# A change to a kernel

A Trainium2 kernel in Tile. Each change is traced through the code before it is run; then its result is given, and at the end why.

## The inputs

From the reference program:

~~~python
D_MODEL = 1024
BATCH = 1
SEQ = 256
DEPTH = 2
N_MIXERS = 4
RMS_EPS = 1e-6
ROPE_THETA = 500000.0
ROPE_FRACTION = 4
A_HEADS = 8
A_HEAD_DIM = D_MODEL // A_HEADS
MOBA_BLOCK = 256
MOBA_TOPK = 3
MOBA_QCHUNK = 16
B_HEADS = 8
B_HEAD_DIM = D_MODEL // (2 * B_HEADS)
B_QBLOCK = 128
SUBLN_EPS = 1e-5
C_WIDTH = D_MODEL
C_BLOCKS = 8
C_BLOCK_DIM = C_WIDTH // C_BLOCKS
C_CONV = 4
LRU_C = 8.0
D_HEADS = 4
D_QK_DIM = D_MODEL // D_HEADS
D_V_DIM = 2 * D_QK_DIM
RET_CHUNK = 128
RET_THETA = 10000.0
GN_EPS = 1e-5
D_FF = 2816
FFN_CONV = 3
kernel_name = "hybrid_moba_diffattn_rglru_retention_trunk"
~~~

The reference program's inputs, by name, type and shape:

~~~text
x: float32 [1, 256, 1024]
norm_mix_g: float32 [2, 1024]
norm_ffn_g: float32 [2, 1024]
norm_final_g: float32 [1024]
a_w_in: float32 [1, 1024, 3072]
a_w_out: float32 [1, 1024, 1024]
b_w_in: float32 [1, 1024, 3072]
b_w_out: float32 [1, 1024, 1024]
b_lam_q1: float32 [1, 64]
b_lam_k1: float32 [1, 64]
b_lam_q2: float32 [1, 64]
b_lam_k2: float32 [1, 64]
b_subln_g: float32 [1, 128]
c_w_in: float32 [0, 1024, 2048]
c_conv_w: float32 [0, 4, 1024]
c_conv_b: float32 [0, 1024]
c_w_a: float32 [0, 8, 128, 128]
c_b_a: float32 [0, 8, 128]
c_w_x: float32 [0, 8, 128, 128]
c_b_x: float32 [0, 8, 128]
c_lambda: float32 [0, 1024]
c_w_out: float32 [0, 1024, 1024]
d_w_in: float32 [0, 1024, 6144]
d_gn_g: float32 [0, 2048]
d_w_out: float32 [0, 2048, 1024]
ffn_w_in: float32 [2, 1024, 5632]
ffn_conv_w: float32 [2, 3, 2816]
ffn_conv_b: float32 [2, 2816]
ffn_w_out: float32 [2, 2816, 1024]
~~~

## The kernel

This version passes the check below.

~~~python
import math
from contextlib import ExitStack, nullcontext
import concourse.bass as bass
import concourse.tile as tile
from concourse import mybir
from concourse._compat import with_exitstack
from concourse.masks import make_identity
F32 = mybir.dt.float32
F32R = mybir.dt.float32r
AF = mybir.ActivationFunctionType
ALU = mybir.AluOpType
PSUM = bass.MemoryType.PSUM
D = 1024
S = 256
NT = S // 128
KT = D // 128
DEPTH = 2
D_FF = 2816
NP = D_FF // 256
RMS_EPS = 1e-6
SUBLN_EPS = 1e-5
LAM_INIT = 0.8 - 0.6 * math.exp(-0.3)
NEG = -1e30
CH = 2048
PER_LAYER = 16 + 3 * NP
ROT = (16, 8)
PRE = 15
PRE2 = 3
@with_exitstack
def tile_trunk(
    ctx: ExitStack,
    tc: tile.TileContext,
    x: bass.AP,
    wts: bass.AP,
    gains: bass.AP,
    conv: bass.AP,
    lams: bass.AP,
    subln: bass.AP,
    rope: bass.AP,
    out: bass.AP,
):
    nc = tc.nc
    const = ctx.enter_context(tc.tile_pool(name="const", bufs=1))
    wpool = ctx.enter_context(tc.tile_pool(name="wpool", bufs=5))
    work = ctx.enter_context(tc.tile_pool(name="work", bufs=2))
    psum = ctx.enter_context(tc.tile_pool(name="psum", bufs=4, space=PSUM))
    def acc():
        return psum.tile([128, 512], F32, name="acc")
    def wk():
        return psum.tile([128, 512], F32, name="wk")
    def arena(shape, dt=F32):
        t = work.tile([128, 1024], F32, name="arena", bufs=10)
        n = 1
        for s in shape:
            n *= s
        t = t[:, :n]
        if dt != F32:
            t = t.bitcast(dt)
        letters = "abcd"[:len(shape)]
        pat = f"p ({' '.join(letters)}) -> p {' '.join(letters)}"
        return t.rearrange(pat, **{c: s for c, s in zip(letters[:-1], shape[:-1])})
    h = [const.tile([128, D], F32, name=f"h{t}") for t in range(NT)]
    g_tiles = {}
    def load_x(t, i):
        c = slice(i * 512, (i + 1) * 512)
        nc.sync.dma_start(h[t][:, c], x[t * 128:(t + 1) * 128, c])
    def load_gain(i):
        row = work.tile([128, D], F32, name="junk", bufs=1)[0:1]
        nc.sync.dma_start(row, gains[i:i + 1, :])
        g_tiles[i] = work.tile([128, D], F32, name="gain", bufs=1)
        nc.gpsimd.partition_broadcast(g_tiles[i], row)
    cm05 = const.tile([128, 4], F32, name="cm05")
    nc.gpsimd.memset(cm05, -0.5)
    warm = const.tile([128, 4], F32, name="warm")
    nc.scalar.activation(warm, cm05, AF.Exp)
    ident = const.tile([128, 128], F32, name="ident")
    make_identity(nc, ident)
    load_gain(0)
    load_x(0, 0)
    raws, WH, WL = {}, {}, {}
    n_chunks = DEPTH * PER_LAYER
    state = {"dma": 0, "split": 0}
    def dma_upto(n):
        while state["dma"] <= min(n, n_chunks - 1):
            c = state["dma"]
            r = wpool.tile([128, CH], F32, name="raw", bufs=3)
            if c == 0:
                for i in range(4):
                    nc.sync.dma_start(r[:, i * 512:(i + 1) * 512], wts[c, :, i * 512:(i + 1) * 512])
                    if i == 1:
                        load_x(1, 0)
            elif c == 1:
                for i in range(2):
                    load_x(i, 1)
                    nc.sync.dma_start(r[:, i * 1024:(i + 1) * 1024], wts[c, :, i * 1024:(i + 1) * 1024])
            else:
                nc.sync.dma_start(r, wts[c])
            raws[c] = r
            state["dma"] += 1
    behind = {}
    def after(engine):
        return tc.issue_after(behind[engine].ins) if engine in behind else nullcontext()
    def split_upto(n):
        while state["split"] < min(n, 2 * n_chunks):
            c, i = divmod(state["split"], 2)
            if i == 0:
                dma_upto(c)
                WH[c] = wpool.tile([128, CH], F32R, name="wh")
                WL[c] = wpool.tile([128, CH], F32R, name="wl")
            w = 512 if c == 0 else 1024
            for s in range(i * 1024, (i + 1) * 1024, w):
                s = slice(s, s + w)
                r = raws[c][:, s]
                with after("act"):
                    nc.scalar.copy(WH[c][:, s], r)
                with after("dve"):
                    nc.vector.tensor_tensor(WL[c][:, s], r, WH[c][:, s].bitcast(F32), op=ALU.subtract)
            state["split"] += 1
            if i == 1:
                raws.pop(c)
                dma_upto(c + 3)
    def pump(c):
        return [(2, lambda: split_upto(2 * c + 1)), (14, lambda: split_upto(2 * c + 2))]
    dma_upto(1)
    mask = const.tile([128, 384], F32, name="mask")
    nc.gpsimd.memset(mask, 0.0)
    for s in (0, 256):
        nc.gpsimd.affine_select(out=mask[:, s:s + 128], in_=mask[:, s:s + 128],
                                compare_op=ALU.is_ge, fill=NEG, base=0,
                                pattern=[[-1, 128]], channel_multiplier=1)
    rope_t = const.tile([128, 192], F32, name="rope")
    nc.sync.dma_start(rope_t, rope)
    conv_t = const.tile([128, DEPTH, 2 * NP, 4], F32, name="conv")
    nc.sync.dma_start(conv_t, conv)
    sub_t = const.tile([128, 1], F32, name="sub")
    nc.sync.dma_start(sub_t, subln)
    lam_t = const.tile([128, 4, 64], F32, name="lamv")
    nc.sync.dma_start(lam_t, bass.AP(tensor=lams.tensor, offset=lams.offset,
                                       ap=[[0, 128], [64, 4], [1, 64]]))
    nlam = const.tile([128, 1], F32, name="nlam")
    gs = const.tile([128, 1], F32, name="gs")
    def lam_setup():
        lp = work.tile([128, 64], F32, name="lp", bufs=1)
        ls = work.tile([128, 2], F32, name="ls", bufs=1)
        for i in range(2):
            nc.vector.tensor_tensor(lp, lam_t[:, 2 * i], lam_t[:, 2 * i + 1], op=ALU.mult)
            nc.vector.reduce_sum(ls[:, i:i + 1], lp, axis=mybir.AxisListType.X)
        le = work.tile([128, 2], F32, name="le", bufs=1)
        nc.scalar.activation(le, ls, AF.Exp)
        nc.vector.scalar_tensor_tensor(nlam, le[:, 1:2], -LAM_INIT, le[:, 0:1],
                                       op0=ALU.add, op1=ALU.subtract)
        nc.vector.tensor_scalar(gs, sub_t, 1.0 - LAM_INIT, None, op0=ALU.mult)
    xh = const.tile([128, NT, KT, 128], F32R, name="xh")
    xl = const.tile([128, NT, KT, 128], F32R, name="xl")
    st = {}
    def cols(i):
        return slice(i * 512, (i + 1) * 512)
    def start_norm(t):
        st[t] = (work.tile([128, D], F32, name="hn"), work.tile([128, 4], F32, name="st"))
    def stats(t, i):
        junk = work.tile([128, D], F32, name="junk", bufs=1)[:, cols(i)]
        return nc.scalar.activation(junk, h[t][:, cols(i)], AF.Square, scale=1.0 / 32.0,
                             accum_out=st[t][1][:, i:i + 1])
    def rstd(t):
        s = st[t][1]
        nc.vector.scalar_tensor_tensor(s[:, 2:3], s[:, 0:1], RMS_EPS, s[:, 1:2],
                                       op0=ALU.add, op1=ALU.add)
        nc.gpsimd.tensor_tensor(s[:, 3:4], s[:, 2:3], cm05[:, 0:1], op=ALU.pow)
    def times_gain(t, i, gi):
        return nc.vector.tensor_tensor(st[t][0][:, cols(i)], h[t][:, cols(i)], g_tiles[gi][:, cols(i)],
                                op=ALU.mult)
    def normalise(t, gi):
        rstd(t)
        for i in range(2):
            r = nc.vector.scalar_tensor_tensor(st[t][0][:, cols(i)], h[t][:, cols(i)], st[t][1][:, 3:4],
                                           g_tiles[gi][:, cols(i)], op0=ALU.mult, op1=ALU.mult)
        return r
    def norm_t(t, i):
        hn, _ = st[t]
        p = wk()
        for k in range(4):
            nc.tensor.transpose(p[:, k * 128:(k + 1) * 128],
                                hn[:, (4 * i + k) * 128:(4 * i + k + 1) * 128], ident)
        p = p.rearrange("p (k q) -> p k q", k=4)
        ks = slice(4 * i, 4 * i + 4)
        a = nc.scalar.copy(xh[:, t, ks], p)
        v = nc.vector.tensor_tensor(xl[:, t, ks], p, xh[:, t, ks].bitcast(F32), op=ALU.subtract)
        if t == 1 and state["split"] > 12:
            behind["act"], behind["dve"] = a, v
    def mm(o, l, r, start, stop):
        return lambda: nc.tensor.matmul(o, l, r() if callable(r) else r, start=start, stop=stop)
    def passes(n, lh, ll, rh, rl):
        return ([(k, lh, rh) for k in range(n)] + [(k, lh, rl) for k in range(n)]
                + [(k, ll, rh) for k in range(n)])
    def run(main, smalls=()):
        n = len(main)
        at = {}
        for pos, f in smalls:
            at.setdefault(min(pos, n), []).append(f)
        for i in range(n + 1):
            for f in at.get(i, []):
                f()
            if i < n:
                main[i]()
    def proj(o, c0, t):
        r = []
        for c in (c0, c0 + 1):
            for k in (0, 2):
                r += proj_part(o, c, 4 * (c - c0), k, t, c == c0 and k == 0, c > c0 and k == 2)
        return r
    def proj_part(o, c, kt, k0, t, first, last):
        r = []
        for ph in range(3):
            for k in (k0, k0 + 1):
                l = (xh, xh, xl)[ph][:, t, kt + k]
                w = (WH, WL, WH)[ph]
                r.append(mm(o, l, lambda w=w, k=k: w[c][:, k * 512:(k + 1) * 512], first and ph == 0 and k == k0,
                            last and ph == 2 and k == k0 + 1))
        return r
    def mixer(layer, base):
        hd = 128 if layer == 0 else 64
        nh = 512 // hd
        half = ROT[layer]
        scale = hd ** -0.5
        o0 = 0 if layer == 0 else 128
        cc = rope_t[:, o0:o0 + 4 * half].rearrange("p (t e) -> p t e", t=2)
        ss = rope_t[:, o0 + 4 * half:o0 + 8 * half].rearrange("p (t e) -> p t e", t=2)
        fill = {}
        tr = {}
        vs = {}
        pt = {}
        oT = {}
        rot = {}
        def evac_qk(p, kind, hf, t):
            r = st[t][1][:, 3:4]
            pv = p.rearrange("p (n e) -> p n e", n=nh)
            q = work.tile([128, nh, hd], F32, name="qsb", bufs=3)
            t1 = work.tile([128, nh, 2 * half], F32, name="rp1", bufs=1)
            t2 = work.tile([128, nh, 2 * half], F32, name="rp2", bufs=1)
            nc.vector.scalar_tensor_tensor(t1, pv[:, :, :2 * half], r,
                                           cc[:, t, None].to_broadcast([128, nh, 2 * half]),
                                           op0=ALU.mult, op1=ALU.mult)
            for i in range(2):
                a, b = slice(i * half, (i + 1) * half), slice((1 - i) * half, (2 - i) * half)
                nc.vector.scalar_tensor_tensor(t2[:, :, a], pv[:, :, b], r,
                                               ss[:, t, None, a].to_broadcast([128, nh, half]),
                                               op0=ALU.mult, op1=ALU.mult)
            nc.vector.tensor_tensor(q[:, :, :2 * half], t1, t2, op=ALU.add)
            nc.scalar.activation(q[:, :, 2 * half:], pv[:, :, 2 * half:], AF.Copy, scale=r)
            rot[kind, hf, t] = q
        def trans(kind, hf, t):
            q = rot.pop((kind, hf, t)).rearrange("p n e -> p (n e)")
            if t == 0:
                tr[kind, hf] = arena([NT, 4, 128])
            p = wk()
            for k in range(4):
                nc.tensor.transpose(p[:, k * 128:(k + 1) * 128], q[:, k * 128:(k + 1) * 128], ident)
            nc.scalar.copy(tr[kind, hf][:, t], p.rearrange("p (k q) -> p k q", k=4))
        def evac_v(p, hf, t):
            if t == 0:
                vs[hf] = arena([NT, 512])
            nc.scalar.activation(vs[hf][:, t], p, AF.Copy, scale=st[t][1][:, 3:4])
        maps = 1 if layer == 0 else 2
        probs = {}
        def scores(hh):
            hf, hl = divmod(hh, 4)
            q, k = tr["q", hf], tr["k", hf]
            es = []
            sm = work.tile([128, 4, 2 * maps], F32, name="smx", bufs=3)
            for m in range(maps):
                r = slice(m * hd, (m + 1) * hd) if maps == 2 else slice(0, 128)
                p = wk()
                for b, (tq, tk) in enumerate(((0, 0), (1, 0), (1, 1))):
                    nc.tensor.matmul(p[:, b * 128:(b + 1) * 128], q[r, tq, hl], k[r, tk, hl],
                                     start=True, stop=True)
                s = work.tile([128, 384], F32, name="sc", bufs=4)
                for tq in range(2):
                    c = slice(0, 128) if tq == 0 else slice(128, 384)
                    i = 2 * m + tq
                    nc.vector.tensor_tensor_reduce(s[:, c], p[:, c], mask[:, c], 1.0, NEG,
                                                   op0=ALU.add, op1=ALU.max,
                                                   accum_out=sm[:, 0, i:i + 1])
                es.append(s)
            nc.vector.tensor_scalar(sm[:, 1], sm[:, 0], -scale, None, op0=ALU.mult)
            for m in range(maps):
                for tq in range(2):
                    c = slice(0, 128) if tq == 0 else slice(128, 384)
                    i = 2 * m + tq
                    nc.scalar.activation(es[m][:, c], es[m][:, c], AF.Exp, bias=sm[:, 1, i:i + 1],
                                         scale=scale, accum_out=sm[:, 2, i:i + 1])
            probs[hh] = (es, sm)
        def weigh(hh):
            es, sm = probs[hh]
            nc.vector.reciprocal(sm[:, 3], sm[:, 2])
            if maps == 2:
                nc.vector.tensor_scalar(sm[:, 3, 2:4], sm[:, 3, 2:4], nlam, None, op0=ALU.mult)
            for tq in range(2):
                c = slice(0, 128) if tq == 0 else slice(128, 384)
                if maps == 1:
                    nc.vector.tensor_scalar(es[0][:, c], es[0][:, c], sm[:, 3, tq:tq + 1], None,
                                            op0=ALU.mult)
                else:
                    nc.vector.tensor_scalar(es[1][:, c], es[1][:, c], sm[:, 3, 2 + tq:3 + tq], None,
                                            op0=ALU.mult)
                    nc.vector.scalar_tensor_tensor(es[0][:, c], es[0][:, c], sm[:, 3, tq:tq + 1],
                                                   es[1][:, c], op0=ALU.mult, op1=ALU.add)
        def trans_p(hh):
            es, _ = probs.pop(hh)
            if hh % 2 == 0:
                pt[hh // 2] = arena([2, 384])
            p = wk()
            for b in range(3):
                nc.tensor.transpose(p[:, b * 128:(b + 1) * 128], es[0][:, b * 128:(b + 1) * 128], ident)
            nc.scalar.copy(pt[hh // 2][:, hh % 2], p[:, :384])
        def oT_of(hf):
            if hf not in oT:
                oT[hf] = (arena([NT, 4, 128], F32R), arena([NT, 4, 128], F32R))
            return oT[hf]
        def av_a(pair):
            hf = pair // 2
            v = vs[hf]
            p = wk()
            for j in range(2):
                hl = (2 * pair + j) % 4
                P = pt[pair][:, j]
                vv = [v[:, t, hl * 128:(hl + 1) * 128] for t in range(2)]
                o = p[:, j * 256:(j + 1) * 256]
                nc.tensor.matmul(o[:, 0:128], vv[0], P[:, 0:128], start=True, stop=True)
                nc.tensor.matmul(o[:, 128:256], vv[0], P[:, 128:256], start=True, stop=False)
                nc.tensor.matmul(o[:, 128:256], vv[1], P[:, 256:384], start=False, stop=True)
            oh, ol = oT_of(hf)
            k = (2 * pair) % 4
            pv = p.rearrange("p (j t q) -> p t j q", j=2, t=2)
            nc.scalar.copy(oh[:, :, k:k + 2], pv)
            nc.vector.tensor_tensor(ol[:, :, k:k + 2], pv, oh[:, :, k:k + 2].bitcast(F32),
                                    op=ALU.subtract)
        on = {}
        def av_b(hf, t):
            v = vs[hf]
            p = wk()
            for hl in range(4):
                P = pt[2 * hf + hl // 2][:, hl % 2]
                vv = [v[:, i, hl * 128:(hl + 1) * 128] for i in range(2)]
                o = p[:, hl * 128:(hl + 1) * 128]
                if t == 0:
                    nc.tensor.matmul(o, P[:, 0:128], vv[0], start=True, stop=True)
                else:
                    nc.tensor.matmul(o, P[:, 128:256], vv[0], start=True, stop=False)
                    nc.tensor.matmul(o, P[:, 256:384], vv[1], start=False, stop=True)
            o = work.tile([128, 4, 128], F32, name="qsb", bufs=3)
            s = work.tile([128, 3, 4], F32, name="sub")
            nc.scalar.activation(o.rearrange("p n e -> p (n e)"), p, AF.Square, scale=128 ** -0.5)
            nc.vector.reduce_sum(s[:, 0], o, axis=mybir.AxisListType.X)
            nc.vector.tensor_scalar(s[:, 1], s[:, 0], SUBLN_EPS, None, op0=ALU.add)
            nc.gpsimd.tensor_tensor(s[:, 2], s[:, 1], cm05, op=ALU.pow)
            nc.vector.tensor_tensor(o, p.rearrange("p (n e) -> p n e", n=4),
                                    s[:, 2, :, None].to_broadcast([128, 4, 128]), op=ALU.mult)
            on[hf, t] = o
        def trans_o(hf, t):
            o = on.pop((hf, t))
            oh, ol = oT_of(hf)
            p = wk()
            for k in range(4):
                nc.tensor.transpose(p[:, k * 128:(k + 1) * 128], o[:, k], ident)
            pv = p.rearrange("p (k q) -> p k q", k=4)
            nc.scalar.activation(oh[:, t], pv, AF.Copy, scale=gs)
            nc.vector.scalar_tensor_tensor(ol[:, t], pv, gs, oh[:, t].bitcast(F32),
                                           op0=ALU.mult, op1=ALU.subtract)
        def ev(time, f, *a):
            sl = int(time)
            fill.setdefault(sl, []).append((int((time - sl) * 24), lambda: f(*a)))
        for i, kind in enumerate("qk"):
            for hf in range(2):
                for t in range(2):
                    ev(4 * hf + 2 * i + t + 1.7, trans, kind, hf, t)
        starts = ((5.05, 5.55, 6.05, 6.55, 9.05, 9.5, 10.0, 10.5) if layer == 0 else
                  (5.05, 6.0, 7.0, 8.0, 9.05, 9.7, 10.4, 11.05))
        for hh, s in enumerate(starts):
            ev(s, scores, hh)
            ev(s + 0.46, weigh, hh)
            ev(s + 0.92, trans_p, hh)
        if layer == 0:
            for i, s in enumerate((10.6, 11.0, 12.3, 12.6)):
                ev(s, av_a, i)
        else:
            for t in range(2):
                ev(10.35 + 0.3 * t, av_b, 0, t)
                ev(11.25 + 0.3 * t, trans_o, 0, t)
                ev(12.35 + 0.3 * t, av_b, 1, t)
                ev(13.25 + 0.3 * t, trans_o, 1, t)
        order = [("q", 0), ("k", 0), ("q", 1), ("k", 1), ("v", 0), ("v", 1)]
        slot = 0
        def evac(p, kind, hf, t):
            return lambda: evac_v(p, hf, t) if kind == "v" else evac_qk(p, kind, hf, t)
        if layer == 0:
            ps = [acc(), acc()]
            main = []
            for c, k, t in ((0, 0, 0), (0, 2, 0), (0, 0, 1), (0, 2, 1),
                            (1, 0, 0), (1, 0, 1), (1, 2, 0), (1, 2, 1)):
                main += proj_part(ps[t], c, 4 * c, k, t, c == 0 and k == 0, c == 1 and k == 2)
            sm = [(1, lambda: times_gain(1, 0, 0)), (2, lambda: split_upto(2)),
                  (5, lambda: times_gain(0, 1, 0)), (6, lambda: norm_t(1, 0)),
                  (9, lambda: times_gain(1, 1, 0)), (12, lambda: split_upto(3)),
                  (13, lambda: norm_t(0, 1)), (20, lambda: norm_t(1, 1)), (21, lambda: split_upto(4))]
            for t in range(2):
                sm += [(28, lambda t=t: stats(t, 0)), (28, lambda t=t: stats(t, 1)),
                       (32, lambda t=t: rstd(t))]
            sm += [(35, lambda: split_upto(5)), (40, lambda: split_upto(6)), (42, evac(ps[0], "q", 0, 0))]
            fill.setdefault(2, []).extend((2, f) for p, f in fill.get(1, []))
            run(main, sm)
            lam_setup()
            fixed.__exit__(None, None, None)
            load_gain(1)
            fill.setdefault(2, []).insert(0, (0, evac(ps[1], "q", 0, 1)))
        for i, (kind, hf) in enumerate(order):
            for t in range(2):
                if layer or slot > 1:
                    if slot == 0:
                        sm = [(2, lambda: norm_t(1, 0)), (2, lambda: norm_t(1, 1))]
                    else:
                        sm = fill.get(slot, [])
                    p = acc()
                    if layer == 0 and slot < 6:
                        for at, n in {2: ((2, 7), (12, 8)), 3: ((2, 9), (12, 10)),
                                      4: ((2, 11), (8, 12), (14, 13), (20, 14)),
                                      5: ((2, 15), (8, 16), (14, 17), (20, 18))}[slot]:
                            sm.append((at, lambda n=n: split_upto(n)))
                    else:
                        sm = pump(base + 2 * i + 3 + t) + sm
                    run(proj(p, base + 2 * i, t), sm)
                    if slot == 0:
                        load_gain(2 * layer + 1)
                    fill.setdefault(slot + 1, []).insert(0, (0, evac(p, kind, hf, t)))
                slot += 1
        b = base + 12
        po = {}
        def part(hf, t, n, lo):
            oh, ol = oT[lo]
            c = b + 2 * lo + n
            r = []
            for ph in range(3):
                for k in range(4):
                    r.append(mm(po[t, n], (oh, oh, ol)[ph][:, t, k],
                                (WH, WL, WH)[ph][c][:, k * 512:(k + 1) * 512],
                                lo == 0 and ph == 0 and k == 0, lo == 1 and ph == 2 and k == 3))
            return r
        for n in range(2):
            for t in range(2):
                po[t, n] = acc()
            run(part(0, 0, n, 0) + part(0, 1, n, 0), fill.get(slot, []) + pump(b + n + 4))
            slot += 1
        split_upto(2 * (b + 6) + 2)
        tail(lambda t: part(1, t, 0, 1), lambda t: part(1, t, 1, 1), po, 2 * layer + 1)
    def tail(m0, m1, po, gi):
        mix = gi == 2
        last = gi == 2 * DEPTH
        def add_h(t, n):
            if n == 0:
                start_norm(t)
            c = cols(n)
            nc.vector.tensor_tensor(h[t][:, c], po[t, n], h[t][:, c], op=ALU.add)
            if mix:
                behind["dve"] = times_gain(t, n, gi)
            behind["act"] = stats(t, n)
            if n == 1:
                if mix:
                    rstd(t)
                else:
                    behind["dve"] = normalise(t, gi)
        run(m0(0) + m1(0), [(12, lambda: add_h(0, 0))])
        add_h(0, 1)
        sm = [(12, lambda: add_h(1, 0))]
        if mix:
            sm += [(4, lambda: norm_t(0, 0)), (10, lambda: norm_t(0, 1))]
        elif not last:
            sm += [(16, lambda: norm_t(0, 0)), (20, lambda: norm_t(0, 1))]
        run(m0(1) + m1(1), sm)
        add_h(1, 1)
    def ffn(layer, base):
        gi = 2 * layer + 1
        def chunk(j, what):
            return base + 3 * j + (0, 1, 2)[what]
        G = {}
        def first_pair(t):
            p = acc()
            r = []
            for u in range(2):
                for ph in range(3):
                    for k in range(KT):
                        r.append(mm(p[:, u * 256:(u + 1) * 256], (xh, xh, xl)[ph][:, t, k],
                                    (WH, WL, WH)[ph][chunk_of[0, u]][:, k * 256:(k + 1) * 256],
                                    ph == 0 and k == 0, ph == 2 and k == KT - 1))
            return p, r
        def form_b(j, u):
            p = wk()
            c = chunk_of[j, u]
            r = []
            for b in range(2):
                for ph in range(3):
                    for k in range(KT):
                        w = (WH, WL, WH)[ph][c].rearrange("p (k b f) -> p k b f", k=KT, b=2)
                        r.append(mm(p[:, b * 256:(b + 1) * 256], w[:, k, b],
                                    (xh, xh, xl)[ph][:, :, k],
                                    ph == 0 and k == 0, ph == 2 and k == KT - 1))
            return p, r
        def post_gate(j, p):
            y = work.tile([128, 2, 256], F32, name="qsb", bufs=3)
            for b in range(2):
                cw = conv_t[:, layer, 2 * j + b]
                pb = p[:, b * 256:(b + 1) * 256]
                nc.scalar.activation(y[:, b], pb, AF.Identity, bias=cw[:, 3:4], scale=cw[:, 2:3])
                for s in (1, 2):
                    nc.vector.scalar_tensor_tensor(y[:, b, s:], pb[:, :256 - s], cw[:, 2 - s:3 - s],
                                                   y[:, b, s:], op0=ALU.mult, op1=ALU.add)
            nc.scalar.activation(y, y, AF.Silu)
            G[j] = y
        def post_up(j, p):
            y = G[j]
            nc.vector.tensor_tensor(y, y, p.rearrange("p (b q) -> p b q", b=2), op=ALU.mult)
            g = arena([2, 2, 256], F32R)
            nc.scalar.copy(g[:, 0], y)
            nc.vector.tensor_tensor(g[:, 1], y, g[:, 0].bitcast(F32), op=ALU.subtract)
            G[j] = g
        po = {}
        def outp(j, t, n):
            g = G[j]
            c = chunk_of[j, 2]
            r = []
            for ph in range(3):
                for k in range(2):
                    r.append(mm(po[t, n], g[:, (0, 0, 1)[ph], k, t * 128:(t + 1) * 128],
                                (WH, WL, WH)[ph][c][:, k * 1024 + n * 512:k * 1024 + (n + 1) * 512],
                                j == 0 and ph == 0 and k == 0, j == NP - 1 and ph == 2 and k == 1))
            return r
        seq = ffn_order()
        chunk_of = {key: base + i for i, key in enumerate(seq)}
        tok = {}
        tok[0], r = first_pair(0)
        run(r, [(36, lambda: norm_t(1, 0)), (41, lambda: norm_t(1, 1))])
        split_upto(2 * (base + 4) + 2)
        load_gain(gi + 1)
        pg = wk()
        pu = wk()
        def turn(t):
            for u, p in enumerate((pg, pu)):
                for b in range(2):
                    nc.tensor.transpose(p[:, b * 256 + t * 128:b * 256 + (t + 1) * 128],
                                        ts[t][:, u * 256 + b * 128:u * 256 + (b + 1) * 128], ident)
        ts = {}
        def evac_tok(t):
            ts[t] = work.tile([128, 512], F32, name="qsb", bufs=3)
            nc.scalar.copy(ts[t], tok[t])
        evac_tok(0)
        tok[1], r = first_pair(1)
        run(r, [(24, lambda: turn(0))])
        evac_tok(1)
        split_upto(2 * (base + 5) + 2)
        p, r = form_b(1, 0)
        def both():
            turn(1)
            post_gate(0, pg)
            post_up(0, pu)
        run(r, [(16, both)])
        post_gate(1, p)
        split_upto(2 * (base + 6) + 2)
        p, r = form_b(1, 1)
        run(r)
        post_up(1, p)
        for t in range(2):
            for n in range(2):
                po[t, n] = acc()
        for j in range(2, NP):
            for u in range(2):
                split_upto(2 * (chunk_of[j, u] + 3) + 2)
                p, r = form_b(j, u)
                run(r)
                (post_gate if u == 0 else post_up)(j, p)
                if u == 0:
                    split_upto(2 * (chunk_of[j, u] + 4) + 2)
                    r = []
                    for t in range(2):
                        for n in range(2):
                            r += outp(j - 2, t, n)
                    run(r)
        split_upto(2 * (base + len(seq) + 2) + 2)
        tail(lambda t: outp(NP - 2, t, 0) + outp(NP - 1, t, 0),
             lambda t: outp(NP - 2, t, 1) + outp(NP - 1, t, 1), po, gi + 1)
    def finish():
        for t in range(NT):
            for i in range(2):
                c = slice(i * 512, (i + 1) * 512)
                nc.sync.dma_start(out[t * 128:(t + 1) * 128, c], st[t][0][:, c])
    fixed = tc.manual_schedule()
    fixed.__enter__()
    w = wk()
    for i in range(PRE):
        nc.tensor.transpose(w[:, :128], ident, ident)
    for t in range(2):
        start_norm(t)
    times_gain(0, 0, 0)
    split_upto(1)
    norm_t(0, 0)
    for i in range(PRE2):
        nc.tensor.transpose(w[:, :128], ident, ident)
    for layer in range(DEPTH):
        base = layer * PER_LAYER
        mixer(layer, base)
        ffn(layer, base + 16)
    finish()
def ffn_order():
    seq = [(0, 0), (0, 1), (1, 0), (1, 1)]
    for j in range(2, NP):
        seq += [(j, 0), (j - 2, 2), (j, 1)]
    seq += [(NP - 2, 2), (NP - 1, 2)]
    return seq
def kernel(**inputs):
    import numpy as np
    import concourse.bacc as _bacc
    import concourse.tile as _tile
    from concourse.bass_utils import run_bass_kernel_spmd as _run
    a = {n: np.ascontiguousarray(np.asarray(v)) for n, v in inputs.items()}
    f = np.float32
    chunks = []
    def rows(w):
        return w.reshape(-1, 128, w.shape[1]).transpose(1, 0, 2)
    for layer, m in enumerate("ab"):
        w = a[f"{m}_w_in"][0]
        for part, hf in ((0, 0), (1, 0), (0, 1), (1, 1), (2, 0), (2, 1)):
            c = rows(w[:, part * D + hf * 512:part * D + (hf + 1) * 512])
            chunks += [c[:, 0:4], c[:, 4:8]]
        w = a[f"{m}_w_out"][0]
        for k in range(2):
            for n in range(2):
                chunks.append(rows(w[k * 512:(k + 1) * 512, n * 512:(n + 1) * 512]))
        wi, wo = a["ffn_w_in"][layer], a["ffn_w_out"][layer]
        for j, u in ffn_order():
            s = slice(j * 256, (j + 1) * 256)
            if u == 2:
                chunks.append(rows(wo[s]))
            else:
                chunks.append(rows(wi[:, u * D_FF:(u + 1) * D_FF][:, s]))
    wts = np.stack([c.reshape(128, CH) for c in chunks])
    gains = np.stack([a["norm_mix_g"][0], a["norm_ffn_g"][0], a["norm_mix_g"][1], a["norm_ffn_g"][1],
                      a["norm_final_g"]])
    conv = np.concatenate([a["ffn_conv_w"], a["ffn_conv_b"][:, None]], axis=1)
    conv = np.ascontiguousarray(conv.reshape(DEPTH, 4, 2 * NP, 128).transpose(3, 0, 2, 1))
    lams = np.stack([a[f"b_lam_{n}"][0] for n in ("q1", "k1", "q2", "k2")])
    subln = np.ascontiguousarray(a["b_subln_g"][0][:, None])
    tables = []
    for half in ROT:
        inv = f(500000.0) ** (-np.arange(0, 2 * half, 2, dtype=f) / f(2 * half))
        ang = np.arange(S, dtype=f)[:, None] * inv.astype(f)[None, :]
        cos = np.cos(ang.astype(np.float64)).astype(f)
        sin = np.sin(ang.astype(np.float64)).astype(f)
        for pair in ((cos, cos), (-sin, sin)):
            t = np.stack(pair, axis=1).reshape(NT, 128, 2 * half).transpose(1, 0, 2)
            tables.append(t.reshape(128, -1))
    rope = np.ascontiguousarray(np.concatenate(tables, axis=1))
    arrays = {"x": a["x"][0], "wts": wts, "gains": gains, "conv": conv, "lams": lams,
              "subln": subln, "rope": rope}
    nc = _bacc.Bacc("TRN2", target_bir_lowering=False, num_devices=1)
    feed, args = {}, []
    for name, v in arrays.items():
        v = np.ascontiguousarray(v)
        feed[f"in_{name}_dram"] = v
        args.append(nc.dram_tensor(f"in_{name}_dram", v.shape, mybir.dt.from_np(v.dtype),
                                   kind="ExternalInput").ap())
    args.append(nc.dram_tensor("out_0_dram", (S, D), F32, kind="ExternalOutput").ap())
    with _tile.TileContext(nc) as tc:
        tile_trunk(tc, *args)
    r = _run(nc, [feed], core_ids=[0])
    return np.asarray(r.results[0]["out_0_dram"]).reshape(1, S, D)
~~~

## The check

Each version is built for the chip and then run in the instruction-level simulator with its race detector on. The run must end, and the outputs must be finite and agree with the reference within bounds. A version can fail by a data race, a semaphore race, a deadlock, NaN or inf, wrong values, a read of memory that it has not written, or a refusal by the build. The simulator fills memory that was never written with NaN and refuses most reads of bytes that still belong to an earlier tile. Tile gives a tile its slot at its first write; tiles of one tag take their slots in the order in which the code first writes them, while other ready work may be reordered; a deadlock over slots is found when the kernel is built. The race detector takes semaphore waits and drains, with what follows from them, as order. Queue order serves between TensorE's matmuls and transposes, except in the row-tile case below; on another engine it does not order a compute instruction's write after an earlier compute instruction's read, whatever the distance. It also counts as data races, when nothing orders them, two engines on one PSUM bank and 32-partition quadrant, reads included; two matmuls from different row tiles of one tiling mode into one bank and quadrant; and two Pool instructions in which different Q7 cores both read or both write the same 16 partitions, the cores being counted from each operand's start partition. A wait on an engine's compute instruction covers its earlier compute instructions. Most reads of SBUF or PSUM bytes last written under another tensor's name are refused, padding included.

## Change 1, to the kernel above

~~~diff
--- before.py
+++ after.py
@@ -128,8 +128,10 @@
         nc.gpsimd.affine_select(out=mask[:, s:s + 128], in_=mask[:, s:s + 128],
                                 compare_op=ALU.is_ge, fill=NEG, base=0,
                                 pattern=[[-1, 128]], channel_multiplier=1)
-    rope_t = const.tile([128, 192], F32, name="rope")
-    nc.sync.dma_start(rope_t, rope)
+    swap = [const.tile([128, 2, S], F32, name=f"swap{i}") for i in range(2)]
+    for w in swap:
+        nc.gpsimd.memset(w, 0.0)
+    swapped = []
     conv_t = const.tile([128, DEPTH, 2 * NP, 4], F32, name="conv")
     nc.sync.dma_start(conv_t, conv)
     sub_t = const.tile([128, 1], F32, name="sub")
@@ -188,15 +190,16 @@
         if t == 1 and state["split"] > 12:
             behind["act"], behind["dve"] = a, v
     def mm(o, l, r, start, stop):
-        return lambda: nc.tensor.matmul(o, l, r() if callable(r) else r, start=start, stop=stop)
+        return lambda: nc.tensor.matmul(o, l() if callable(l) else l, r() if callable(r) else r,
+                                        start=start, stop=stop)
     def passes(n, lh, ll, rh, rl):
         return ([(k, lh, rh) for k in range(n)] + [(k, lh, rl) for k in range(n)]
                 + [(k, ll, rh) for k in range(n)])
-    def run(main, smalls=()):
+    def run(main, smalls=(), unit=1):
         n = len(main)
         at = {}
         for pos, f in smalls:
-            at.setdefault(min(pos, n), []).append(f)
+            at.setdefault(min(pos * unit, n), []).append(f)
         for i in range(n + 1):
             for f in at.get(i, []):
                 f()
@@ -219,43 +222,36 @@
         return r
     def mixer(layer, base):
         hd = 128 if layer == 0 else 64
-        nh = 512 // hd
         half = ROT[layer]
         scale = hd ** -0.5
-        o0 = 0 if layer == 0 else 128
-        cc = rope_t[:, o0:o0 + 4 * half].rearrange("p (t e) -> p t e", t=2)
-        ss = rope_t[:, o0 + 4 * half:o0 + 8 * half].rearrange("p (t e) -> p t e", t=2)
         fill = {}
         tr = {}
         vs = {}
         pt = {}
         oT = {}
-        rot = {}
-        def evac_qk(p, kind, hf, t):
-            r = st[t][1][:, 3:4]
-            pv = p.rearrange("p (n e) -> p n e", n=nh)
-            q = work.tile([128, nh, hd], F32, name="qsb", bufs=3)
-            t1 = work.tile([128, nh, 2 * half], F32, name="rp1", bufs=1)
-            t2 = work.tile([128, nh, 2 * half], F32, name="rp2", bufs=1)
-            nc.vector.scalar_tensor_tensor(t1, pv[:, :, :2 * half], r,
-                                           cc[:, t, None].to_broadcast([128, nh, 2 * half]),
-                                           op0=ALU.mult, op1=ALU.mult)
+        tab = work.tile([128, 2, S], F32, name="tab", bufs=1)
+        nc.sync.dma_start(tab, rope[layer])
+        def tables():
+            p = wk()
+            for t in range(NT):
+                nc.tensor.transpose(p[:, t * 128:(t + 1) * 128],
+                                    st[t][1][:, 3:4].to_broadcast([128, 128]), ident)
             for i in range(2):
-                a, b = slice(i * half, (i + 1) * half), slice((1 - i) * half, (2 - i) * half)
-                nc.vector.scalar_tensor_tensor(t2[:, :, a], pv[:, :, b], r,
-                                               ss[:, t, None, a].to_broadcast([128, nh, half]),
-                                               op0=ALU.mult, op1=ALU.mult)
-            nc.vector.tensor_tensor(q[:, :, :2 * half], t1, t2, op=ALU.add)
-            nc.scalar.activation(q[:, :, 2 * half:], pv[:, :, 2 * half:], AF.Copy, scale=r)
-            rot[kind, hf, t] = q
-        def trans(kind, hf, t):
-            q = rot.pop((kind, hf, t)).rearrange("p n e -> p (n e)")
-            if t == 0:
-                tr[kind, hf] = arena([NT, 4, 128])
-            p = wk()
-            for k in range(4):
-                nc.tensor.transpose(p[:, k * 128:(k + 1) * 128], q[:, k * 128:(k + 1) * 128], ident)
-            nc.scalar.copy(tr[kind, hf][:, t], p.rearrange("p (k q) -> p k q", k=4))
+                nc.vector.tensor_tensor(tab[:, i], p[:, :S], tab[:, i], op=ALU.mult)
+        def evac_qk(p, kind, hf, j):
+            if j == 0:
+                tr[kind, hf] = arena([4, S])
+            q = tr[kind, hf][:, 2 * j:2 * j + 2]
+            pv = p.rearrange("p (n q) -> p n q", n=2)
+            w = swap[len(swapped) % 2]
+            swapped.append(w)
+            for o in range(0, 128, hd):
+                for a, b in ((o, o + 32), (o + 32, o)):
+                    nc.scalar.copy(w[a:a + half], pv[b:b + half])
+            n = 128 - hd + 32 + half
+            nc.vector.tensor_tensor(q, pv, tab[:, 0, None].to_broadcast([128, 2, S]), op=ALU.mult)
+            nc.vector.tensor_tensor(w[:n], w[:n], tab[:n, 1, None].to_broadcast([n, 2, S]), op=ALU.mult)
+            nc.vector.tensor_tensor(q[:n], q[:n], w[:n], op=ALU.add)
         def evac_v(p, hf, t):
             if t == 0:
                 vs[hf] = arena([NT, 512])
@@ -271,8 +267,8 @@
                 r = slice(m * hd, (m + 1) * hd) if maps == 2 else slice(0, 128)
                 p = wk()
                 for b, (tq, tk) in enumerate(((0, 0), (1, 0), (1, 1))):
-                    nc.tensor.matmul(p[:, b * 128:(b + 1) * 128], q[r, tq, hl], k[r, tk, hl],
-                                     start=True, stop=True)
+                    nc.tensor.matmul(p[:, b * 128:(b + 1) * 128], q[r, hl, tq * 128:(tq + 1) * 128],
+                                     k[r, hl, tk * 128:(tk + 1) * 128], start=True, stop=True)
                 s = work.tile([128, 384], F32, name="sc", bufs=4)
                 for tq in range(2):
                     c = slice(0, 128) if tq == 0 else slice(128, 384)
@@ -369,68 +365,82 @@
         def ev(time, f, *a):
             sl = int(time)
             fill.setdefault(sl, []).append((int((time - sl) * 24), lambda: f(*a)))
-        for i, kind in enumerate("qk"):
-            for hf in range(2):
-                for t in range(2):
-                    ev(4 * hf + 2 * i + t + 1.7, trans, kind, hf, t)
-        starts = ((5.05, 5.55, 6.05, 6.55, 9.05, 9.5, 10.0, 10.5) if layer == 0 else
-                  (5.05, 6.0, 7.0, 8.0, 9.05, 9.7, 10.4, 11.05))
+        starts = ((5.6, 5.95, 6.6, 6.95, 9.5, 9.85, 10.6, 10.95) if layer == 0 else
+                  (5.5, 6.3, 7.1, 7.9, 9.5, 9.9, 10.5, 10.9))
         for hh, s in enumerate(starts):
             ev(s, scores, hh)
             ev(s + 0.46, weigh, hh)
             ev(s + 0.92, trans_p, hh)
         if layer == 0:
-            for i, s in enumerate((10.6, 11.0, 12.3, 12.6)):
+            for i, s in enumerate((7.5, 8.5, 12.3, 12.6)):
                 ev(s, av_a, i)
         else:
             for t in range(2):
-                ev(10.35 + 0.3 * t, av_b, 0, t)
-                ev(11.25 + 0.3 * t, trans_o, 0, t)
+                ev(9.0 + 0.3 * t, av_b, 0, t)
+                ev(10.0 + 0.3 * t, trans_o, 0, t)
                 ev(12.35 + 0.3 * t, av_b, 1, t)
                 ev(13.25 + 0.3 * t, trans_o, 1, t)
-        order = [("q", 0), ("k", 0), ("q", 1), ("k", 1), ("v", 0), ("v", 1)]
+        def form_b(o, c0, hl):
+            r = []
+            for c in (c0, c0 + 1):
+                for ph in range(3):
+                    for k in range(4):
+                        w = (WH, WL, WH)[ph]
+                        r.append(mm(o, lambda w=w, c=c, k=k: w[c][:, k * 512 + hl * 128:
+                                                                 k * 512 + (hl + 1) * 128],
+                                    (xh, xh, xl)[ph][:, :, 4 * (c - c0) + k],
+                                    c == c0 and ph == 0 and k == 0, c > c0 and ph == 2 and k == 3))
+            return r
+        def later(f, *a):
+            fill.setdefault(slot + 1, []).insert(0, (0, lambda: f(*a)))
         slot = 0
-        def evac(p, kind, hf, t):
-            return lambda: evac_v(p, hf, t) if kind == "v" else evac_qk(p, kind, hf, t)
-        if layer == 0:
-            ps = [acc(), acc()]
-            main = []
-            for c, k, t in ((0, 0, 0), (0, 2, 0), (0, 0, 1), (0, 2, 1),
-                            (1, 0, 0), (1, 0, 1), (1, 2, 0), (1, 2, 1)):
-                main += proj_part(ps[t], c, 4 * c, k, t, c == 0 and k == 0, c == 1 and k == 2)
-            sm = [(1, lambda: times_gain(1, 0, 0)), (2, lambda: split_upto(2)),
-                  (5, lambda: times_gain(0, 1, 0)), (6, lambda: norm_t(1, 0)),
-                  (9, lambda: times_gain(1, 1, 0)), (12, lambda: split_upto(3)),
-                  (13, lambda: norm_t(0, 1)), (20, lambda: norm_t(1, 1)), (21, lambda: split_upto(4))]
+        for i, (kind, hf) in enumerate((("v", 0), ("q", 0), ("k", 0), ("q", 1), ("k", 1), ("v", 1))):
+            if layer == 0 and i == 0:
+                ps = [acc(), acc()]
+                main = []
+                for c, k, t in ((0, 0, 0), (0, 2, 0), (0, 0, 1), (0, 2, 1),
+                                (1, 0, 0), (1, 0, 1), (1, 2, 0), (1, 2, 1)):
+                    main += proj_part(ps[t], c, 4 * c, k, t, c == 0 and k == 0, c == 1 and k == 2)
+                sm = [(1, lambda: times_gain(1, 0, 0)), (2, lambda: split_upto(2)),
+                      (5, lambda: times_gain(0, 1, 0)), (6, lambda: norm_t(1, 0)),
+                      (9, lambda: times_gain(1, 1, 0)), (12, lambda: split_upto(3)),
+                      (13, lambda: norm_t(0, 1)), (20, lambda: norm_t(1, 1)), (21, lambda: split_upto(4))]
+                for t in range(2):
+                    sm += [(28, lambda t=t: stats(t, 0)), (28, lambda t=t: stats(t, 1)),
+                           (32, lambda t=t: rstd(t))]
+                sm += [(35, lambda: split_upto(5)), (40, lambda: split_upto(6)),
+                       (42, lambda: evac_v(ps[0], 0, 0)), (44, tables)]
+                run(main, sm)
+                lam_setup()
+                fixed.__exit__(None, None, None)
+                slot = 1
+                load_gain(1)
+                later(evac_v, ps[1], 0, 1)
+                slot = 2
+                continue
             for t in range(2):
-                sm += [(28, lambda t=t: stats(t, 0)), (28, lambda t=t: stats(t, 1)),
-                       (32, lambda t=t: rstd(t))]
-            sm += [(35, lambda: split_upto(5)), (40, lambda: split_upto(6)), (42, evac(ps[0], "q", 0, 0))]
-            fill.setdefault(2, []).extend((2, f) for p, f in fill.get(1, []))
-            run(main, sm)
-            lam_setup()
-            fixed.__exit__(None, None, None)
-            load_gain(1)
-            fill.setdefault(2, []).insert(0, (0, evac(ps[1], "q", 0, 1)))
-        for i, (kind, hf) in enumerate(order):
-            for t in range(2):
-                if layer or slot > 1:
-                    if slot == 0:
-                        sm = [(2, lambda: norm_t(1, 0)), (2, lambda: norm_t(1, 1))]
-                    else:
-                        sm = fill.get(slot, [])
-                    p = acc()
-                    if layer == 0 and slot < 6:
-                        for at, n in {2: ((2, 7), (12, 8)), 3: ((2, 9), (12, 10)),
-                                      4: ((2, 11), (8, 12), (14, 13), (20, 14)),
-                                      5: ((2, 15), (8, 16), (14, 17), (20, 18))}[slot]:
-                            sm.append((at, lambda n=n: split_upto(n)))
-                    else:
-                        sm = pump(base + 2 * i + 3 + t) + sm
+                sm = fill.get(slot, [])
+                if slot == 0:
+                    sm = [(2, lambda: norm_t(1, 0)), (2, lambda: norm_t(1, 1))]
+                if slot == 1:
+                    sm.append((2, tables))
+                p = acc()
+                if layer == 0 and slot < 6:
+                    for at, n in {2: ((2, 7), (12, 8)), 3: ((2, 9), (12, 10)),
+                                  4: ((2, 11), (8, 12), (14, 13), (20, 14)),
+                                  5: ((2, 15), (8, 16), (14, 17), (20, 18))}[slot]:
+                        sm.append((at, lambda n=n: split_upto(n)))
+                else:
+                    sm = pump(base + 2 * i + 3 + t) + sm
+                if kind == "v":
                     run(proj(p, base + 2 * i, t), sm)
                     if slot == 0:
                         load_gain(2 * layer + 1)
-                    fill.setdefault(slot + 1, []).insert(0, (0, evac(p, kind, hf, t)))
+                    later(evac_v, p, hf, t)
+                else:
+                    run(form_b(p[:, :S], base + 2 * i, 2 * t) + form_b(p[:, S:], base + 2 * i, 2 * t + 1),
+                        sm, unit=2)
+                    later(evac_qk, p, kind, hf, t)
                 slot += 1
         b = base + 12
         po = {}
@@ -624,9 +634,14 @@
     def rows(w):
         return w.reshape(-1, 128, w.shape[1]).transpose(1, 0, 2)
     for layer, m in enumerate("ab"):
+        half = ROT[layer]
+        perm = np.concatenate([np.arange(half), np.arange(2 * half, 32 + half),
+                               np.arange(half, 2 * half), np.arange(32 + half, 8 * half)])
+        perm = (np.arange(0, 512, 8 * half)[:, None] + perm).reshape(-1)
         w = a[f"{m}_w_in"][0]
-        for part, hf in ((0, 0), (1, 0), (0, 1), (1, 1), (2, 0), (2, 1)):
-            c = rows(w[:, part * D + hf * 512:part * D + (hf + 1) * 512])
+        for part, hf in ((2, 0), (0, 0), (1, 0), (0, 1), (1, 1), (2, 1)):
+            c = w[:, part * D + hf * 512:part * D + (hf + 1) * 512]
+            c = rows(c if part == 2 else c[:, perm])
             chunks += [c[:, 0:4], c[:, 4:8]]
         w = a[f"{m}_w_out"][0]
         for k in range(2):
@@ -646,16 +661,17 @@
     conv = np.ascontiguousarray(conv.reshape(DEPTH, 4, 2 * NP, 128).transpose(3, 0, 2, 1))
     lams = np.stack([a[f"b_lam_{n}"][0] for n in ("q1", "k1", "q2", "k2")])
     subln = np.ascontiguousarray(a["b_subln_g"][0][:, None])
-    tables = []
-    for half in ROT:
+    rope = np.zeros((DEPTH, 128, 2, S), f)
+    rope[:, :, 0] = 1
+    for layer, half in enumerate(ROT):
         inv = f(500000.0) ** (-np.arange(0, 2 * half, 2, dtype=f) / f(2 * half))
         ang = np.arange(S, dtype=f)[:, None] * inv.astype(f)[None, :]
-        cos = np.cos(ang.astype(np.float64)).astype(f)
-        sin = np.sin(ang.astype(np.float64)).astype(f)
-        for pair in ((cos, cos), (-sin, sin)):
-            t = np.stack(pair, axis=1).reshape(NT, 128, 2 * half).transpose(1, 0, 2)
-            tables.append(t.reshape(128, -1))
-    rope = np.ascontiguousarray(np.concatenate(tables, axis=1))
+        cos = np.cos(ang.astype(np.float64)).astype(f).T
+        sin = np.sin(ang.astype(np.float64)).astype(f).T
+        for o in range(0, 128, 8 * half):
+            for at, s in ((o, -sin), (o + 32, sin)):
+                rope[layer, at:at + half, 0] = cos
+                rope[layer, at:at + half, 1] = s
     arrays = {"x": a["x"][0], "wts": wts, "gains": gains, "conv": conv, "lams": lams,
               "subln": subln, "rope": rope}
     nc = _bacc.Bacc("TRN2", target_bir_lowering=False, num_devices=1)
~~~

### Trace

1. The hunks in the diff's order.
 - Constants: `rope_t` goes. Two `swap` tiles [128, 2, 256] come in, zeroed on Pool.
 - `mm` now also accepts a callable left operand. `run` gets `unit`, which multiplies the filler positions.
 - `mixer` head: tags `rp1`, `rp2` and the function `trans` go. Tag `tab` (bufs=1), `tables()` and a transposed-layout `evac_qk` come in, writing `tr[kind, hf]` as [4, 256].
 - `scores`: q is indexed `[r, hl, tq * 128:...]` and k `[r, hl, tk * 128:...]`.
 - Event times change, a mixer `form_b` and `later` are new, and the projection order becomes v0, q0, k0, q1, k1, v1.
 - Host: weight columns are permuted, chunks reordered, and `rope` becomes [2, 128, 2, 256].

2. Space. Does the growth overflow SBUF?
 - const: h 8192, xh and xl 16384, swap 4096, ident 512, mask 1536, conv 704, lam 1024, small tiles about 160 with padding. Sum 32608.
 - wpool: raw 24576, wh and wl 81920. Sum 106496.
 - work: arena 40960, junk 4096, gain 4096, hn 8192, qsb 6144, sc 6144, tab 2048, small tiles about 800. Sum about 72480.
 - The total is about 211580, against about 208 KiB usable as the Trainium skill's SBUF page gives it. It fits, narrowly.

3. `tables`. Each transpose takes `st[t][1][:, 3:4]` broadcast to [128, 128], so output row p, column q holds rstd of token q. Both halves of `tab` are multiplied by it. Layer 0 runs it at 44, after `rstd` at 32. Layer 1 runs it in slot 1, after `rstd(1)` in the previous tail. The first `evac_qk` comes in slot 3. Each `tensor_tensor` has one PSUM input, which is legal. Closed by `(44, tables)` and `sm.append((2, tables))`.

4. Rope rows. Does `w[:n]` hold unwritten or wrong rows?
 - Layer 0: half 16, n = 48. The copies write rows 0-15 from 32-47 and rows 32-47 from 0-15. Rows 16-31 are the memset zeros.
 - Layer 1: half 8, n = 104. Copies start at 0, 32, 64 and 96. Rows 8-15 keep finite layer 0 values, but the sine table is zero there, and rows 64 and up were memset.
 - The signs are -sin at `o` and +sin at `o + 32`. `perm` for half 16 is 0-15, 32-47, 16-31, 48-127, which puts the pair partner at row 32. For half 8 it is 0-7, 16-39, 8-15, 40-63, with the partner at 32 too. Closed by `rope[layer, at:at + half, 1] = s`.

5. Layout and heads. Heads 0 and 1 score at 5.6 and 5.95. They need hl 0 and 1 of k0, evacuated with j=0 at the start of slot 5. Heads 2 and 3 score at 6.6, after j=1 at slot 6. In layer 1 heads 0 and 1 are at 5.5 and 6.3, and heads 2 and 3 at 7.1 and 7.9. Closed by `later(evac_qk, p, kind, hf, t)`.

6. PSUM groups. `p[:, :S]` completes its 24 matmuls before `p[:, S:]` starts in the same bank. The second start clears written-bits only of a finished group, and the data stays, as the Trainium skill's PSUM page states. Closed.

7. Weight readiness for the new matmul order. `run(..., unit=2)` has 48 matmuls. Are all columns of a chunk split before they are read?
 - The layer 0 opening ends with `(40, lambda: split_upto(6))`, so split steps 0-5 are done: chunks 0, 1 and 2.
 - Slot 2 is i=1, kind q, with c0 = 2, reading chunks 2 and 3. Its fillers are `2: ((2, 7), (12, 8))`. With `min(pos * unit, n)` they land before matmul 4 and matmul 24.
 - At 4, `split_upto(7)` runs step 6: chunk 3, i=0. It allocates `WH[3]` and `WL[3]` and writes columns 0-1023 only.
 - `form_b` for hl=0: matmuls 0-11 use chunk 2, 12-23 use chunk 3. The loop is `for ph in range(3): for k in range(4)`, so matmul 12 is k=0, 13 is k=1, and 14 is k=2.
 - Matmul 14 reads `w[c][:, k * 512 + hl * 128: ...]`, that is `WH[3][:, 1024:1152]`. Matmul 15 reads 1536:1664. Matmuls 18 and 19 read the same columns of `WL[3]`.
 - Step 7, which writes columns 1024-2047, is issued only before matmul 24.

8. Can anything write those columns earlier? `fill[2]` holds only `evac_v`. `lam_setup` and `load_gain` do not split. `WH[3]` exists as a key from matmul 4, so no key error stops the build. Tile derives dependencies from program order, so the later write is put behind the read. The read does not wait for it.
 - The old `proj` took k0=0 of chunk 3 at matmuls 12-17 and k0=2 from 18, with `split_upto(8)` at 12. The halves were in time there. The new order visits all four k in each phase, and this is what breaks it.

9. What do the bytes hold? Tags `wh` and `wl` have five slots each. Chunk 3 is the fourth tile and takes a slot that nothing used before. Columns 1024-1151 have therefore never been written. The read is of unwritten memory, and the fill there would be NaN.

10. Slot 4 repeats it. Chunks 4 and 5 are read and fillers `(2, 11), (8, 12)` land at 4 and 16. Matmul 14 reads k=2 of chunk 5 before step 11 runs at 16. Slots 6 to 11, and slots 0 to 11 of layer 1, use `pump(base + 2 * i + 3 + t)`, which stays ahead. For slot 6, slot 5 has already reached `split_upto(18)`, so chunks 6 and 7 are complete.

11. Arena and wh slots. By slot 8 of layer 0 the arena has had vs0, q0, k0, pt0, q1, pt1, oh and ol, eight tiles for ten slots, and k1 is the ninth. vs0, q0 and k0 are free before pt2 and vs1. For wh, chunk c needs c-5 released, which has happened in every slot. No slot deadlock is found.

12. Weighing. The slot 2 read of `WH[3][:, 1024:1152]` at matmul 14 precedes its only write on every schedule, and it comes before the slot 4 repeat. The forecast is a failure by a read of memory never written. The less likely label is NaN, should the fill be noticed only as it propagates.

Verdict before the run: it reads memory that it has not written, or goes out of bounds (chance of passing: 3 in 100).

### Result

The version read memory that it had not written, or went out of bounds.

~~~text
RuntimeError: Attempt to read data for sbuf tensor wh_295 (id: 50) accessed memory that's uninitialized
~~~

## Trying a fix

Step 7 found this: the uninitialized `wh_295` (id: 50) is likely `WH[3]`, read at matmul 14 before its second half is split; step 10 names the repeat. A repair can place step 7 in slot 2 and step 11 in slot 4 no later than matmul 14.

~~~diff
--- before.py
+++ after.py
@@ -427,6 +427,6 @@
                 p = acc()
                 if layer == 0 and slot < 6:
-                    for at, n in {2: ((2, 7), (12, 8)), 3: ((2, 9), (12, 10)),
-                                  4: ((2, 11), (8, 12), (14, 13), (20, 14)),
+                    for at, n in {2: ((2, 7), (6, 8)), 3: ((2, 9), (12, 10)),
+                                  4: ((2, 11), (6, 12), (14, 13), (20, 14)),
                                   5: ((2, 15), (8, 16), (14, 17), (20, 18))}[slot]:
                         sm.append((at, lambda n=n: split_upto(n)))
~~~

Doubled by `unit=2`, position 6 puts both second-half splits before matmul 12, the first that touches chunk 3 or chunk 5. Slots 3 and 5 read chunks already complete, and the pumps stay ahead. No tile is added, and chunk 5 reuses chunk 0's slot, long released, so space and slot order hold. What remains is a fault hidden behind the early stop, such as wrong rope values or a race in the new evacuation. Chance of passing: 87 in 100.

The patched version passed the check.

The run confirms that both early splits let the version pass with the whole layout kept. The two changed lines were tested together, so neither is proven alone; a chip was not tried. The patch cures the fault: each second half is written ahead of its first read, and Tile orders the read behind it. It gives up only the later issue of two splits. The code shows no further place to mend.

## Why change 1 failed

The check decides the case: it refuses most reads of memory that was never written, this matmul's among them. Tile takes dependencies from code order, so a split placed after a read is made to wait for that read and cannot supply it.

Before the change the fillers were not scaled. `(12, 8)` came before matmul 12, and `proj` read k 2 and 3 of the second chunk only from matmul 18.

By the code a chip would be harmed too: the q projection would multiply by whatever the slot held (not run).

The trace in hindsight. The forecast was right. Step 7 decided it, by setting the fillers against the k=2 read, and step 9 settled the label by finding the slot unused before. One sentence of step 8 is false: the order of k alone does not break it. Unscaled, `(12, 8)` would land before matmul 12 and so in time for the k=2 read at 14, while the old order with that filler at 24 would also read k=2 too early, at 18. In slot 2 the scaling by `unit=2` is what breaks it, and the patched version passes with the new order of k left in place. In slot 4 the new order is needed as well, since `(8, 12)` scaled to 16 would still come before the old order's k=2 read at 18. Step 5 also gives 6.6 for both heads 2 and 3 of layer 0; head 3 scores at 6.95, and the closing stands. The result settles step 12's doubt between an unwritten read and NaN. Step 10's repeat was not reported by the failing run, which stopped earlier; the patched version mends it as well. Its pass also supports the closings on space, rope layout and slots, in lines it leaves unchanged.

To carry over. When a change reorders the matmuls of a projection or rescales filler positions, list for each chunk half the matmul index of its first read and the index at which its split is issued, because Tile cannot make a read wait for a write that comes later in the code.
